# A change to a kernel

A Trainium2 kernel in Tile. Each change is traced through the code before it is run; then its result is given, and at the end why.

## The inputs

From the reference program:

~~~python
D_MODEL = 1024
BATCH = 1
SEQ = 512
DEPTH = 2
GRID_W = 64
CTX_LEN = 256
QBLOCK = 128
ROPE_THETA = 10000.0
NORM_EPS = 1e-6
NEG_INF = -1e30
DIFF_HEADS = 4
DIFF_QK_DIM = 32
DIFF_V_DIM = 64
SWA_Q_HEADS = 4
SWA_KV_HEADS = 2
SWA_HEAD_DIM = 64
WINDOW = 128
MLA_HEADS = 4
MLA_Q_RANK = 192
MLA_KV_RANK = 128
MLA_NOPE_DIM = 64
MLA_ROPE_DIM = 32
MLA_V_DIM = 64
GQA_Q_HEADS = 4
GQA_KV_HEADS = 2
GQA_HEAD_DIM = 64
FFN_DIM = 2816
CONV_WIDTH = 3
N_MOD = 6
DIFF_COLS = 4 * DIFF_HEADS * DIFF_QK_DIM + DIFF_HEADS * DIFF_V_DIM
SWA_COLS = (SWA_Q_HEADS + 2 * SWA_KV_HEADS) * SWA_HEAD_DIM
MLA_COLS = MLA_Q_RANK + MLA_KV_RANK + MLA_ROPE_DIM
GQA_COLS = (GQA_Q_HEADS + 2 * GQA_KV_HEADS) * GQA_HEAD_DIM
IN_COLS = DIFF_COLS + SWA_COLS + MLA_COLS + GQA_COLS
MIX_WIDTH = (DIFF_HEADS * DIFF_V_DIM + SWA_Q_HEADS * SWA_HEAD_DIM
             + MLA_HEADS * MLA_V_DIM + GQA_Q_HEADS * GQA_HEAD_DIM)
kernel_name = "hybrid_head_group_diffusion_trunk"
def setup_inputs(seed: int = 0) -> dict:
    key = jax.random.key(seed)
    keys = iter(jax.random.split(key, 32))
    L, D = DEPTH, D_MODEL
    def normal(shape, scale):
        return jax.random.normal(next(keys), shape, jnp.float32) * scale
    def gain(shape):
        return 1.0 + normal(shape, 0.05)
    return {
        "x": normal((BATCH, SEQ, D), 1.0),
        "c": normal((BATCH, D), 1.0),
        "ctx": normal((BATCH, CTX_LEN, D), 1.0),
        "c_ctx": normal((D,), 1.0),
        "w_mod": normal((L, D, N_MOD * D), 0.5 * D ** -0.5),
        "b_mod": normal((L, N_MOD * D), 0.01),
        "g_mix_pre": gain((L, D)),
        "g_mix_post": gain((L, D)),
        "g_ffn_pre": gain((L, D)),
        "g_ffn_post": gain((L, D)),
        "w_in": normal((L, D, IN_COLS), D ** -0.5),
        "diff_lam_q1": normal((L, DIFF_QK_DIM), 0.1),
        "diff_lam_k1": normal((L, DIFF_QK_DIM), 0.1),
        "diff_lam_q2": normal((L, DIFF_QK_DIM), 0.1),
        "diff_lam_k2": normal((L, DIFF_QK_DIM), 0.1),
        "diff_g_sub": gain((L, DIFF_V_DIM)),
        "swa_sink": normal((L, SWA_Q_HEADS), 1.0),
        "mla_g_q": gain((L, MLA_Q_RANK)),
        "mla_g_kv": gain((L, MLA_KV_RANK)),
        "mla_w_uq": normal((L, MLA_Q_RANK, MLA_HEADS * (MLA_NOPE_DIM + MLA_ROPE_DIM)), MLA_Q_RANK ** -0.5),
        "mla_w_ukv": normal((L, MLA_KV_RANK, MLA_HEADS * (MLA_NOPE_DIM + MLA_V_DIM)), MLA_KV_RANK ** -0.5),
        "gqa_g_q": gain((L, GQA_HEAD_DIM)),
        "gqa_g_k": gain((L, GQA_HEAD_DIM)),
        "w_out": normal((L, MIX_WIDTH, D), MIX_WIDTH ** -0.5),
        "ffn_w_up": normal((L, D, 2 * FFN_DIM), D ** -0.5),
        "ffn_conv_w": normal((L, CONV_WIDTH, 2 * FFN_DIM), CONV_WIDTH ** -0.5),
        "ffn_conv_b": normal((L, 2 * FFN_DIM), 0.01),
        "ffn_w_down": normal((L, FFN_DIM, D), FFN_DIM ** -0.5),
    }
def setup_inputs(seed=0):
    import zlib
    import numpy as np
    out = dict(_drawn_inputs(seed))
    spreads = {}
    factors = {'g_mix_pre': 2.896,
     'g_ffn_post': 2.824,
     'diff_lam_k1': 3.392,
     'diff_lam_q2': 6.309,
     'diff_lam_k2': 8.0,
     'diff_g_sub': 13.042,
     'swa_sink': 64.0,
     'mla_g_q': 8.0,
     'mla_g_kv': 6.954,
     'gqa_g_q': 8.0,
     'gqa_g_k': 8.0,
     'ffn_conv_b': 8.0}
    for name, (base, spread) in spreads.items():
        noise = np.random.default_rng([zlib.crc32(name.encode()), seed]).standard_normal(out[name].shape)
        drawn = base * np.exp(spread * noise) if base else spread * noise
        out[name] = jnp.asarray(drawn.astype(out[name].dtype))
    for name, factor in factors.items():
        out[name] = (out[name] * factor).astype(out[name].dtype)
    return out
~~~

## The kernel

This version passes the check below. Parts that the changes do not touch are left out, as marked.

~~~python
import math
from contextlib import ExitStack
import numpy as np
import concourse.bacc as bacc
import concourse.bass as bass
import concourse.tile as tile
from concourse import mybir
from concourse.bass_utils import run_bass_kernel_spmd
F32 = mybir.dt.float32
F32R = mybir.dt.float32r
AF = mybir.ActivationFunctionType
ALU = mybir.AluOpType
AX = mybir.AxisListType
PSUM = bass.MemoryType.PSUM
DRAM = bass.MemoryType.DRAM
P = 128
D = 1024
KD = D // P
S = 512
C = 256
T = S + C
GAP = 2
L = 2
FFN = 2816
NF = FFN // P
# ... lines 26 to 39 left out
def _in_cols():
# ... lines 41 to 57 left out
    vs = list(range(o1 + 384, o1 + 512)) + list(range(o3 + 384, o3 + 512))
# ... lines 59 to 73 left out
PC_LAYER = {}
# ... lines 75 to 80 left out
def _tables():
    pos = np.arange(S)
# ... lines 83 to 108 left out
def host_arrays(inp):
    f = {k: np.asarray(v) for k, v in inp.items()}
# ... lines 111 to 113 left out
    a["cv"] = np.broadcast_to(np.stack([f["c"][0], f["c_ctx"]])[None], (P, 2, D))
    tiles, (vd, vs) = _in_cols()
    wi = f["w_in"]
    a["win"] = np.stack([_ktiles(_take(wi, t)) for t in tiles], 1)
    a["winv"] = np.stack([_ktiles(_take(wi, t)) for t in (vd, vs)], 1)
    a["xn"] = np.concatenate([f["x"][0], f["ctx"][0]], 0).reshape(T // P, P, D)
    a["ct"] = np.stack([f["c"][0], f["c_ctx"]], 1).reshape(KD, P, 2).transpose(1, 0, 2)
    wm = f["w_mod"][0][:, :2 * D].reshape(KD, P, 2, 4, 256).transpose(3, 1, 0, 2, 4)
    a["wm0"] = wm[:, :, :, ::-1].reshape(4, P, KD, 512)
    wk = f["w_mod"][0].reshape(D, 6, D)[:, [2, 4, 3]].reshape(KD, P, 6, 512)
    a["wmk"] = wk.transpose(2, 1, 0, 3)
    a["wmod"] = f["w_mod"].reshape(L, D, 6, KD, P).transpose(0, 2, 3, 4, 1)
# ... lines 126 to 133 left out
    a["wout"] = f["w_out"].reshape(L, KD, P, D)
    a["wup"] = _ktiles(f["ffn_w_up"].reshape(L, D, 2 * NF, P).transpose(0, 2, 1, 3))
    a["wdn"] = f["ffn_w_down"].reshape(L, NF, P, D)
# ... lines 137 to 142 left out
    for l in range(L):
# ... lines 144 to 150 left out
        put("cb", l, _col(f["ffn_conv_b"][l]))
        put("gsub", l, f["diff_g_sub"][l][r % 64])
        put("gq", l, f["gqa_g_q"][l][d64])
        put("gk", l, f["gqa_g_k"][l][d64])
        mq = np.ones((P, 2), np.float32)
        mq[:, 0] = f["mla_g_q"][l][:128]
        mq[:64, 1] = f["mla_g_q"][l][128:]
        put("mq", l, mq)
        put("mkv", l, f["mla_g_kv"][l])
        put("sink", l, np.broadcast_to(f["swa_sink"][l][None], (P, 4)))
    a["pc"] = pc
    lam = np.stack([f["diff_lam_q1"], f["diff_lam_k1"], f["diff_lam_q2"], f["diff_lam_k2"]], 1)
    a["lam"] = np.broadcast_to(lam[None], (P,) + lam.shape)
    a["rope"], a["mask"], a["sel"] = _tables()
    a["ident"] = np.eye(P, dtype=np.float32)
    return {k: np.ascontiguousarray(v) for k, v in a.items()}
def _rot_cols_mla():
    out = []
    for half in range(2):
        for h in range(4):
            for ax in range(2):
                for i in range(8):
                    out.append(h * 96 + ax * 16 + half * 8 + i)
    return out
I32 = mybir.dt.int32
PB, PP = (5, 5), (3, 3)
ORDER = ("DQ0 DK0 Vd DQ1 late SK d0 ahead mask DK1 + SQ0 d1 GK Vs + d2 s0 + d3 GQ1 SQ1 + GQ0 s1 + s2 lam g0 + "
# ... lines 178 to 183 stand in the diff
        self.c = [pool.tile([P, KD, C + GAP], F32R, tag="hc", name="hc") for _ in range(2)]
    def seg(self, part, k, o, n):
        return self.x[part][:, k, o:o + n] if o < S else self.c[part][:, k, GAP + o - S:GAP + o - S + n]
    def gapped(self, part, k):
        return self.c[part][:, k]
class Prog:
    def __init__(self, tc, I, out, dump=None):
        self.tc, self.nc, self.I, self.out = tc, tc.nc, I, out
        self.dump = dump or {}
        self.ps = {}
    def pcc(self, l, name, j=0, n=1):
        o, _ = PC_LAYER[name]
        return self.pc[l][:, o + j:o + j + n]
    def split(self, src, hi, lo, eng):
        self.nc.scalar.activation(out=hi, in_=src, func=AF.Copy)
        n = src.shape[-1]
        step = 256 if eng is self.nc.gpsimd and len(src.shape) == 2 else n
        for o in range(0, n, step):
            c = slice(o, min(n, o + step)) if step < n else slice(None)
            a, b, d = (src[:, c], hi[:, c], lo[:, c]) if step < n else (src, hi, lo)
            eng.tensor_tensor(out=d, in0=a, in1=b.bitcast(F32), op=ALU.subtract)
    def weights(self, src, cols, pool=None, tags=("wh", "wl"), bufs=2, eng=None, raw="wr"):
        nc = self.nc
        raw = (self.wp if raw == "wr" else pool).tile([P, 1024], F32, tag=raw, bufs=3 if raw == "wr" else 2, name="wr")
        self.gate = nc.sync.dma_start(out=raw[:, :cols], in_=src)
        hi = (pool or self.wp).tile([P, 1024], F32R, tag=tags[0], bufs=bufs, name="wh")
        lo = (pool or self.wp).tile([P, 1024], F32R, tag=tags[1], bufs=bufs, name="wl")
        self.split(raw[:, :cols], hi[:, :cols], lo[:, :cols], eng or nc.gpsimd)
        return hi, lo
    def mm3(self, ps, lh, ll, rh, rl, first, last):
        mm = self.nc.tensor.matmul
        mm(ps, lh, rh, start=first, stop=False)
        mm(ps, lh, rl, start=False, stop=False)
        mm(ps, ll, rh, start=False, stop=last)
    def bank(self, tag):
        return self.ps[tag][0].tile([P, 512], F32, tag=tag, bufs=self.ps[tag][1], name=tag)
    def psum(self, st, name, **tags):
        p = st.enter_context(self.tc.tile_pool(name=name, bufs=1, space=PSUM, reuse_waits="tile"))
        self.ps.update({k: (p, v) for k, v in tags.items()})
    def wide(self, name, tag="A"):
        p, n = self.ps[tag]
        return p.tile([P, 1024], F32, tag=tag, bufs=n, name=name)
    def rsqrt(self, ss, n, inv):
        nc = self.nc
        v, y, w = (self.sp.tile([P, 12], F32, tag=t, bufs=2, name=t)[:, :n] for t in ("rs_v", "rs_y", "rs_w"))
        nc.vector.tensor_scalar(out=v, in0=ss, scalar1=inv, scalar2=EPS, op0=ALU.mult, op1=ALU.add)
        nc.vector.tensor_scalar(out=y.bitcast(I32), in0=v.bitcast(I32), scalar1=-0.5, scalar2=float(0x5F3759DF),
                                op0=ALU.mult, op1=ALU.add)
        nc.vector.tensor_scalar(out=v, in0=v, scalar1=-0.5, scalar2=None, op0=ALU.mult)
        for _ in range(3):
            if n == 1:
                nc.vector.scalar_tensor_tensor(out=w, in0=y, scalar=y, in1=v, op0=ALU.mult, op1=ALU.mult)
            else:
                nc.vector.tensor_tensor(out=w, in0=y, in1=y, op=ALU.mult)
                nc.vector.tensor_tensor(out=w, in0=w, in1=v, op=ALU.mult)
            nc.vector.scalar_tensor_tensor(out=y, in0=w, scalar=1.5, in1=y, op0=ALU.add, op1=ALU.mult)
        return y
    def bcast(self, cols, nt, tag):
        ps = self.bank(tag)
# ... lines 243 to 245 left out
    def run(self):
        tc, nc, I = self.tc, self.nc, self.I
        with ExitStack() as st:
            cp = st.enter_context(tc.tile_pool(name="const", bufs=1))
# ... lines 250 to 253 left out
            self.wp = st.enter_context(tc.tile_pool(name="wp", bufs=2))
            self.hp = st.enter_context(tc.tile_pool(name="hp", bufs=2))
            self.sp = st.enter_context(tc.tile_pool(name="small", bufs=2))
            self.dp = st.enter_context(tc.tile_pool(name="dram", bufs=1, space=DRAM))
            self.xs = self.dp.tile([T // P, P, D], F32, name="xs")
            self.ys = [self.dp.tile([KD, P, T], F32, name=f"ys{l}") for l in range(L)]
# ... lines 260 to 262 left out
    def layer(self, l, h):
        self.l, self.nb = l, PB[l]
        tc = self.tc
        tiles = [0, 1, 2, 3] if l == L - 1 else [4, 5, 0, 1, 2, 3]
        with ExitStack() as st:
            with tc.tile_pool(name=f"mixa{l}", bufs=1, reuse_waits="tile") as ma:
                with ExitStack() as s2:
                    self.psum(s2, f"psM{l}", A=2, pj=1, po=1, tp=2)
                    self.mq = s2.enter_context(tc.tile_pool(name=f"mixp{l}", bufs=1, reuse_waits="tile"))
                    if l == 0:
                        with tc.tile_pool(name="pre", bufs=1, reuse_waits="tile") as fp:
                            h = self.start(ma, fp)
                    self.mix(l, h, P * len(tiles), ma)
                self.psum(st, f"psD{l}", dn=2)
                with ExitStack() as s2:
                    self.psum(s2, f"psT{l}", tr=4)
                    h, up = self.wout(l, tiles, ma, s2.enter_context(tc.tile_pool(name=f"wo{l}", bufs=1, reuse_waits="tile")))
            with tc.tile_pool(name=f"ffn{l}", bufs=1, reuse_waits="tile") as fp:
                return self.ffn_main(l, tiles, fp, h, up)
    def start(self, ma, fp):
        nc, I, cp = self.nc, self.I, self.cp
# ... lines 284 to 312 left out
        def norm(o, n):
# ... lines 314 to 322 left out
            rs = self.rsqrt(ss[:, :n // P], n // P, 1.0 / D)
# ... lines 324 to 335 left out
        for c in range(4):
# ... lines 337 to 353 left out
            for k in (2 * c, 2 * c + 1):
                shift(k, 0, S)
            if c < 2:
                with self.tc.issue_after(self.gate.ins):
                    ws.append(self.weights(I["win"][0, (DQ0, DK0)[c]].rearrange("p k c -> p (k c)"), KD * P))
            if c == 1:
                norm(S, C)
        for k in range(KD):
            shift(k, S, C)
        self.early = ws
        return h
    def late(self):
        nc, I, cp = self.nc, self.I, self.cp
# ... lines 367 to 369 left out
        nc.sync.dma_start(out=self.sel, in_=I["sel"])
        self.lamv = cp.tile([P, L, 4, 32], F32, name="lamv")
        nc.sync.dma_start(out=self.lamv, in_=I["lam"])
        for l in range(1, L):
            nc.sync.dma_start(out=self.pc[l], in_=I["pc"][l])
        self.lam, self.gsub = [], []
        self.lams(0)
    def dump_hl(self, name, h, n):
        o = self.dump[name]
        for k in range(KD):
            for x in range(2):
                for a, b in ((0, S), (S, C)):
                    self.nc.gpsimd.dma_start(out=o[x * D + k * P:x * D + (k + 1) * P, a:a + b], in_=h.seg(x, k, a, b).bitcast(F32))
    def lams(self, l):
# ... lines 384 to 386 left out
        nc.vector.tensor_tensor(out=pr, in0=self.lamv[:, l, 0:4:2, :], in1=self.lamv[:, l, 1:4:2, :], op=ALU.mult)
        s = self.sp.tile([P, 2], F32, tag="ls", bufs=1, name="ls")
        nc.vector.tensor_reduce(out=s, in_=pr, axis=AX.X, op=ALU.add)
        nc.scalar.activation(out=s, in_=s, func=AF.Exp)
        lam = cp.tile([P, 1], F32, name=f"lam{l}")
        nc.vector.tensor_tensor(out=lam, in0=s[:, 0:1], in1=s[:, 1:2], op=ALU.subtract)
        nc.vector.tensor_scalar(out=lam, in0=lam, scalar1=li, scalar2=None, op0=ALU.add)
        self.lam.append(lam)
        g = cp.tile([P, 1], F32, name=f"gs{l}")
        nc.vector.tensor_scalar(out=g, in0=self.pcc(l, "gsub"), scalar1=1.0 - li, scalar2=None, op0=ALU.mult)
        self.gsub.append(g)
    def cond(self, fp):
        cb = [fp.tile([P, D], F32, name=f"cb{v}") for v in range(2)]
        for v in range(2):
            self.nc.sync.dma_start(out=cb[v], in_=self.I["cv"][:, v])
            self.nc.scalar.activation(out=cb[v], in_=cb[v], func=AF.Silu)
        return cb
    def mod_steps(self, fp, blocks, cb, bufs):
        nc = self.nc
        queue, todo = [], list(blocks)
        def load():
            if todo:
                raw = fp.tile([P, D], F32, tag="wm", bufs=bufs, name="wm")
                l, ch, f, _ = key = todo.pop(0)
                nc.sync.dma_start(out=raw, in_=self.I["wmod"][l, ch, f])
                queue.append((key, raw))
        def go():
            if not queue:
                return
            (l, ch, f, vs), raw = queue.pop(0)
            for v in vs:
                j = raw if v == vs[-1] else fp.tile([P, D], mybir.dt.bfloat16, tag="junk", bufs=1, name="junk")
                nc.vector.scalar_tensor_tensor(out=j, in0=raw, scalar=1.0, in1=cb[v], op0=ALU.mult, op1=ALU.mult,
                                               accum_out=self.mods[l][:, ch, f, v:v + 1])
            load()
            if f == KD - 1:
                m = self.mods[l][:, ch, :, 0:len(vs)]
                nc.vector.tensor_tensor(out=m, in0=m, in1=self.pcc(l, "bm", ch * KD, KD).unsqueeze(2).to_broadcast([P, KD, len(vs)]), op=ALU.add)
        for _ in range(bufs - 1):
            load()
        return go
    def mod_load(self, i, x):
        w = self.mq.tile([P, 4, 512], F32, tag="wk", bufs=2, name="wk")
        self.nc.sync.dma_start(out=w, in_=self.I["wmk"][i, :, 4 * x:4 * x + 4])
        return w
    def mod_rows(self, ps, w, x):
        for j in range(4):
            self.nc.tensor.matmul(ps[32 * j:32 * j + 32], self.ctz[:, 4 * x + j], w[:, j], start=x == 0, stop=x == 1, tile_position=(0, 32 * j))
    def mod_cols(self, ps, pool, tag):
        nc = self.nc
        row = pool.tile([P, 512], F32, tag="row", bufs=1, name="row")
        nc.scalar.activation(out=row, in_=ps, func=AF.Copy)
        mt = self.bank(tag)
        for j in range(4):
            nc.tensor.matmul(mt[:, 2 * j:2 * j + 2], row[:, j * P:(j + 1) * P], self.fold[:, 0:2], start=True, stop=True)
        return mt
    def mod_chunk(self, i, ws):
        ps = self.bank("tp")
        for x in range(2):
            self.mod_rows(ps, ws[x], x)
        mt = self.mod_cols(ps, self.mq, "tp")
        ch, f = (2, 4, 3)[i // 2], i % 2 * 4
# ... lines 449 to 455 stand in the diff
    def gates(self, l, kind, t, cg, pool, bufs):
        nc = self.nc
        v = t >= 4
        if v not in cg:
            c = self.sp.tile([P, KD], F32, tag="gate", bufs=2, name="gate")
            nc.vector.tensor_tensor(out=c, in0=self.mods[l][:, 2 if kind == "mix" else 5, :, int(v)],
                                    in1=self.pcc(l, "gmo" if kind == "mix" else "gfo", 0, KD), op=ALU.mult)
            dg = pool.tile([P, D], F32, tag="dgs", bufs=1, name="dgs").rearrange("p (k f) -> p k f", k=KD)
            nc.gpsimd.tensor_tensor(out=dg, in0=self.ident.unsqueeze(1).to_broadcast([P, KD, P]),
                                    in1=c.unsqueeze(2).to_broadcast([P, KD, P]), op=ALU.mult)
            cg[v] = pool.tile([P, D], F32, tag="cg", bufs=bufs, name="cg")
            for i in range(2):
                ps = self.bank("tr")
                nc.tensor.matmul(ps, self.onesp, dg[:, 4 * i:4 * i + 4].rearrange("p k f -> p (k f)"), start=True, stop=True)
                nc.scalar.activation(out=cg[v][:, i * 512:(i + 1) * 512], in_=ps, func=AF.Copy)
        return cg[v]
    def coefs(self, l, kind, tiles):
        c0, out = (0 if kind == "mix" else 3), {}
        for v in ((1, 0) if tiles[0] >= 4 else (0,)):
            sc = self.sp.tile([P, KD], F32, tag="coef", bufs=2, name="coef")
            self.nc.vector.scalar_tensor_tensor(out=sc, in0=self.mods[l][:, c0 + 1, :, v], scalar=1.0,
                                                in1=self.pcc(l, "gmp" if kind == "mix" else "gfp", 0, KD), op0=ALU.add, op1=ALU.mult)
            out[v] = (sc, self.mods[l][:, c0, :, v])
        return out
    def post_norm(self, y, cg, xsrc, dst, pool, eng):
        nc = self.nc
# ... lines 482 to 493 stand in the diff
        sc, sh = coef
        o = t * P if t < 4 else GAP + (t - 4) * P
        hi, lo = (a[:, :, o:o + P] for a in (h.x if t < 4 else h.c))
        for i in (0, 4):
            ps = self.bank("tr")
            m = pool.tile([P, 4, P], F32, tag="m", bufs=2, name="m")
            for k in range(4):
                nc.tensor.transpose(ps[:, k * P:(k + 1) * P], x[:, (i + k) * P:(i + k + 1) * P], self.ident)
            for k in range(4):
                src, a, b = ps[:, k * P:(k + 1) * P], sc[:, i + k:i + k + 1], sh[:, i + k:i + k + 1]
                if i:
                    nc.vector.tensor_scalar(out=m[:, k], in0=src, scalar1=a, scalar2=b, op0=ALU.mult, op1=ALU.add)
                else:
                    nc.scalar.activation(out=m[:, k], in_=src, func=AF.Identity, bias=b, scale=a)
            self.split(m, hi[:, i:i + 4], lo[:, i:i + 4], nc.vector if i else nc.gpsimd)
    def proj(self, l, m, h, n, mp, early=False, scale=1.0, sq=None):
        nc = self.nc
        hi, lo = self.early.pop(0) if early and self.early else self.weights(self.I["win"][l, m].rearrange("p k c -> p (k c)"), KD * P)
        wide = self.wide("pw") if early else None
        p = self.mq.tile([P, T], F32, tag="p", bufs=PP[self.l], name="p")
        for o, w in (((S, C), (0, S)) if l else ((0, S), (S, C))):
            if o >= n:
                continue
            ps = (self.bank("tp") if o else wide[:, :w]) if early else self.bank("pj")
            for k in range(KD):
                self.mm3(ps[:, :w], hi[:, k * P:(k + 1) * P], lo[:, k * P:(k + 1) * P],
                         h.seg(0, k, o, w), h.seg(1, k, o, w), k == 0, k == KD - 1)
            nc.scalar.activation(out=p[:, o:o + w], in_=ps[:, :w], func=AF.Copy if isinstance(scale, float) else AF.Identity, scale=scale)
# ... lines 522 to 524 left out
    def rope(self, p, tab, mp, rows=None):
        nc = self.nc
        ct, st = (self.ropet[:, 0], self.ropet[:, 1]) if tab == 64 else (self.ropet[:, 2], self.ropet[:, 3])
        u = self.mq.tile([P, T], F32, tag="u", bufs=1, name="u")[:, :S]
        if rows is None:
            nc.vector.tensor_tensor(out=u[0:64], in0=p[64:128, :S], in1=st[64:128], op=ALU.mult)
            nc.vector.tensor_tensor(out=u[64:128], in0=p[0:64, :S], in1=st[0:64], op=ALU.mult)
            a, b = 0, 128
        else:
            nc.vector.tensor_tensor(out=u[64:96], in0=p[96:128, :S], in1=st[96:128], op=ALU.mult)
            nc.vector.scalar_tensor_tensor(out=u[96:128], in0=p[64:96, :S], scalar=-1.0, in1=st[64:96], op0=ALU.mult, op1=ALU.mult)
            a, b = 64, 128
        nc.gpsimd.tensor_tensor(out=p[a:b, :S], in0=p[a:b, :S], in1=ct[a:b], op=ALU.mult)
        nc.vector.tensor_tensor(out=p[a:b, :S], in0=p[a:b, :S], in1=u[a:b], op=ALU.add)
    def hilo(self, p, n, mp, a=0, b=P):
        f = self.mq.tile([P, 2, T], F32R, tag="f", bufs=2, name="f")
        self.split(p[a:b, :n], f[a:b, 0, :n], f[a:b, 1, :n], self.nc.gpsimd)
        return f
    def scratch(self):
        return self.dp.tile([2, P, T], F32, tag="sc", bufs=16, name="sc")
    def op(self, mp):
        return mp.tile([P, 2, T], F32R, tag="op", bufs=4, name="op")
    def headnorm(self, p, n, g, selcol, mp, pattern, tag, ut):
        nc = self.nc
        nt = n // P
        sq = self.mb.tile([P, T], F32, tag=ut, bufs=self.nb, name="sq")
# ... lines 551 to 554 left out
        rs = self.rsqrt(ss[:, :2 * nt], 2 * nt, 1.0 / 64)
        self.spread(p, n, rs, g, pattern, mp, tag, ut)
    def spread(self, p, n, rs, g, pattern, mp, tag, ut):
        nc = self.nc
        nt = n // P
        le = (self.mq if ut == "u" else self.mb).tile([P, T], F32, tag=ut, bufs=1 if ut == "u" else self.nb, name="le")
        if pattern == 32:
            nc.gpsimd.tensor_copy(le[:, :n].rearrange("p (t x h j) -> p t x h j", x=2, h=2, j=32),
                                  rs.rearrange("p (t h) -> p t h", h=2).unsqueeze(2).unsqueeze(4).to_broadcast([P, nt, 2, 2, 32]))
        else:
            nc.gpsimd.tensor_copy(le[:, :n].rearrange("p (t j) -> p t j", j=64), rs.unsqueeze(2).to_broadcast([P, 2 * nt, 64]))
        for o, w in ((0, S), (S, C)):
            if o < n:
                rb = self.bcast(lambda t: le[:, o + t * P:o + (t + 1) * P], w // P, tag)
                nc.vector.scalar_tensor_tensor(out=p[:, o:o + w], in0=p[:, o:o + w], scalar=g, in1=rb[:, :w], op0=ALU.mult, op1=ALU.mult)
    def fullnorm(self, p, n, rs, g):
        for o, w in ((0, S), (S, C)):
            if o < n:
                rb = self.bcast(lambda t: rs[:, o // P + t:o // P + t + 1].to_broadcast([P, P]), w // P, "pj")
                self.nc.vector.scalar_tensor_tensor(out=p[:, o:o + w], in0=p[:, o:o + w], scalar=g, in1=rb[:, :w], op0=ALU.mult, op1=ALU.mult)
    def vweights(self, l, j):
        return [self.weights(self.I["winv"][l, j][:, 4 * i:4 * i + 4].rearrange("p k c -> p (k c)"), 1024,
                             eng=None if l or j else self.nc.vector) for i in range(2)]
    def vpair(self, ps, t0, ws, h):
        mm = self.nc.tensor.matmul
        for t in (t0, t0 + 1):
# ... lines 581 to 598 left out
    def vsplit(self, vt, t, ps):
        src = ps.rearrange("p (t d) -> p t d", d=64)
# ... lines 601 to 616 left out
    def rot(self, l, m, h, n, mp):
# ... lines 618 to 626 left out
        elif m == GK:
            p = self.proj(l, m, h, n, mp, sq=sq)
            rs = self.sums([(sq, P)], n, self.sel[:, 0:2], 64)
# ... lines 630 to 662 left out
        self.gate = self.nc.sync.dma_start(out=o[64:96, :, :n].bitcast(F32), in_=rs[:, a:a + 32, :n].rearrange("h r n -> r h n"))
        return o
    def softmax(self, mp, passes, qcol, keys, fac, sink=None, mask=None):
# ... lines 666 to 683 left out
        ps = full[:, base:base + nk]
        st = self.sp.tile([P, 4], F32, tag="st", bufs=8, name="st")
        mx, nm, rs, es = (st[:, i:i + 1] for i in range(4))
        if fac is None:
# ... lines 688 to 690 left out
            scale = 1.0
        else:
            scale, ns = fac
            nc.vector.tensor_reduce(out=mx, in_=ps[:, :nk], axis=AX.X, op=ALU.max)
            nc.vector.tensor_tensor(out=nm, in0=mx, in1=ns, op=ALU.mult)
        pt = self.mb.tile([P, T], F32, tag="P", bufs=self.nb, name="P")
# ... lines 697 to 732 left out
    def values(self, c, kts, pos, ptile, vt, vh, yrow, y):
# ... lines 734 to 737 left out
        for i in range(0, len(kts), 2):
            pair = kts[i:i + 2]
# ... lines 740 to 752 left out
        tmp = self.mb.tile([P, 256], F32, tag="to", bufs=1, name="to")[yrow:yrow + 64]
        dst = y[yrow:yrow + 64, c * 256:(c + 1) * 256]
# ... lines 755 to 763 left out
    def mix(self, l, h, TQ, mp):
        tc, nc, I = self.tc, self.nc, self.I
        with ExitStack() as st:
            self.mb = st.enter_context(tc.tile_pool(name=f"mixb{l}", bufs=1, reuse_waits="tile"))
# ... lines 768 to 773 left out
    def streams(self, l, h, TQ, mp, nsink):
# ... lines 775 to 789 left out
        ops = {}
        held = []
        def diff(hd):
# ... lines 793 to 797 left out
            def fin(yt=y["d"]):
# ... lines 799 to 817 left out
            return self.mb.tile([P, T], F32, tag="P", bufs=self.nb, name="yr")
# ... lines 819 to 841 left out
        def mask():
            raw = self.mq.tile([P, T], F32, tag="p", bufs=PP[self.l], name="mraw")
# ... lines 844 to 868 left out
        for _ in range(4):
# ... lines 870 to 879 left out
    def mla(self, l, h, TQ, mp, res):
        nc, I = self.nc, self.I
# ... lines 882 to 889 left out
        tmp = [self.hp.tile([P, KD * S], F32R, tag="hx", name="mt") for _ in range(2)]
# ... lines 891 to 911 left out
        for pr in range(2):
            m = slice(pr * P, (pr + 1) * P)
            res["k"].append(self.parts(lambda ps, o, w: self.mm3(ps[:, :w], wkh[:, m], wkl[:, m], kvh[:, o:o + w], kvl[:, o:o + w], True, True), T, mp))
        yield
        wqh, wql = self.weights(I["wuq"][l].rearrange("p k c -> p (k c)"), 768)
        def up(ps, o, w, m):
            for k in range(2):
                c = slice(k * 384 + m * P, k * 384 + (m + 1) * P)
                r = P if k == 0 else 64
                self.mm3(ps[:, :w], wqh[:r, c], wql[:r, c], cq[k][0][:r, o:o + w], cq[k][1][:r, o:o + w], k == 0, k == 1)
        qr = self.mq.tile([P, T], F32, tag="p", bufs=PP[self.l], name="qr")
        for o, w in ((0, S), (S, C)):
            if o < TQ:
                ps = self.bank("pj")
                up(ps, o, w, 2)
                nc.scalar.activation(out=qr[:, o:o + w], in_=ps[:, :w], func=AF.Copy)
        self.rope(qr, 32, mp)
        res["qr"] = self.rot_scratch(self.hilo(qr, TQ, mp), TQ, 0, 64, 64)
        res["q"] = [self.parts(lambda ps, o, w: up(ps, o, w, pr), TQ, mp) for pr in range(2)]
        yield
    def parts(self, make, n, mp):
        nc = self.nc
        f = self.mq.tile([P, 2, T], F32R, tag="f", bufs=2, name="f")
        for o, w in ((0, S), (S, C)):
            if o < n:
                ps = self.bank("pj")
                make(ps, o, w)
                self.split(ps[:, :w], f[:, 0, o:o + w], f[:, 1, o:o + w], nc.vector)
# ... lines 940 to 942 left out
    def token_mm(self, ps, ah, al, bh, bl, first, last):
        mm = self.nc.tensor.matmul
        for i, (a, b) in enumerate(((ah, bh), (ah, bl), (al, bh))):
            for c in (slice(0, 512), slice(512, 1024)):
                mm(ps[:, c], a, b[:, c], start=first and i == 0, stop=last and i == 2)
    order = (0, 1, 2, 3, 6, 7, 4, 5)
    def out_operands(self, l, mp, TQ, tag, stage):
# ... lines 950 to 952 left out
        for i in range(0, t.shape[1] // T, 2):
            k = self.order[len(self.yh)]
            self.yh[k] = hi, lo = [t[:, (i + x) * T:(i + x + 1) * T] for x in range(2)]
            raw = stage()
            self.nc.sync.dma_start(out=raw[:, :TQ], in_=self.ys[l][k][:, :TQ])
            self.split(raw[:, :TQ], hi[:, :TQ], lo[:, :TQ], self.nc.vector)
    def wout(self, l, tiles, ma, wop):
        nc, I = self.nc, self.I
        TQ = P * len(tiles)
        ws = dict(zip(self.order, self.wo))
        for j, k in enumerate(self.order[2:]):
            ws[k] = self.weights(I["wout"][l, k], D, wop, ("woh", "wol"), 6, nc.vector if j % 2 else None, "wr" if j < 2 else "xr")
        self.out_operands(l, ma, TQ, "v", lambda: wop.tile([P, D], F32, tag="x1", bufs=2, name="yr"))
        yh = self.yh
        h = Hidden(self.hp)
        if tiles[0] >= 4:
            for a in h.c:
                nc.gpsimd.memset(a[:, :, 0:GAP].bitcast(F32), 0.0)
        cg = {}
        coef = self.coefs(l, "ffn", tiles)
        pend = []
        pss = {}
        for i, t in enumerate(tiles):
            c = slice(t * P, (t + 1) * P)
            ts = tiles[:2] if i == 0 else tiles[i:i + 1] if i > 1 else ()
            for a in ts:
                pss[a] = self.wide("wo", "dn")
            for k, a in [(k, a) for k in self.order[:5] for a in ts] + [(k, a) for a in ts for k in self.order[5:]]:
                b = slice(a * P, (a + 1) * P)
                self.token_mm(pss[a], yh[k][0][:, b], yh[k][1][:, b], *ws[k], k == self.order[0], k == self.order[-1])
            ps = pss[t]
            x = wop.tile([P, D], F32, tag="x1", bufs=2, name="x1")
            g = self.gates(l, "mix", t, cg, wop, 1)
            rest = [f() for f in pend]
            self.post_norm(ps, g, (self.xs if l else I["xn"])[t], x, wop, nc.vector)
            nc.sync.dma_start(out=self.xs[t], in_=x)
            if f"xm{l}" in self.dump:
                nc.gpsimd.dma_start(out=self.dump[f"xm{l}"][c], in_=x)
            if t == tiles[-1]:
                s1, s2 = ((0, 2 * P), (2 * P, P)) if l == L - 1 else ((S, C), (0, 3 * P))
                up = [(m, self.wide("ue", "dn"), self.weights(I["wup"][l, m].rearrange("p k c -> p (k c)"), KD * P)) for m in (0, NF)]
                self.up_part(*up[0], h, s1)
            for f in rest:
                f()
            pend = [lambda x=x, t=t: self.pre_norm(x, t, coef[t >= 4], h, wop)]
        self.up_part(*up[0], h, s2)
        self.up_part(*up[1], h, s1)
        pend[0]()()
        self.up_part(*up[1], h, s2)
        return h, up
    def up_part(self, m, ps, w, h, *segs):
        hi, lo = w
        for o, n in segs:
# ... lines 1006 to 1026 stand in the diff
                        _, ps, w = early[0]
                        self.up_part(*early.pop(0), h, (3 * P, P))
                    else:
# ... lines 1030 to 1090 stand in the diff
        if not last:
            self.earlyv = self.vweights(l + 1, 0), {}
            raw = self.wp.tile([P, 1024], F32, tag="wr", bufs=3, name="vr")
            for i, t in enumerate((4, 0)):
                ps = self.wide("ve", "dn")[:, :512]
                self.vpair(ps, t, self.earlyv[0], hn)
                r = self.earlyv[1][t] = raw[:, i * 512:(i + 1) * 512]
                nc.scalar.activation(out=r, in_=ps, func=AF.Copy)
                if i == 0:
                    pend[0]()()
        su.close()
        return None if last else hn
def kernel(**inputs):
    arrays = host_arrays(inputs)
    nc = bacc.Bacc("TRN2", target_bir_lowering=False, num_devices=1, dynamic_dma_scratch_size=1024)
    I = {k: nc.dram_tensor(k, a.shape, mybir.dt.from_np(a.dtype), kind="ExternalInput").ap() for k, a in arrays.items()}
    out = nc.dram_tensor("out", [S // P, P, D], F32, kind="ExternalOutput").ap()
    with tile.TileContext(nc, schedule_with_timeline_sim=True) as tc:
        Prog(tc, I, out).run()
    r = run_bass_kernel_spmd(nc, [arrays], core_ids=[0])
    o = np.asarray(r.results[0]["out"])
    return o.reshape(1, S, D)
~~~

## The check

Each version is built for the chip and then run in the instruction-level simulator with its race detector on. The run must end, and the outputs must be finite and agree with the reference within bounds. A version can fail by a data race, a semaphore race, a deadlock, NaN or inf, wrong values, a read of memory that it has not written, or a refusal by the build. The simulator fills memory that was never written with NaN and refuses most reads of bytes that still belong to an earlier tile. Tile gives a tile its slot at its first write; tiles of one tag take their slots in the order in which the code first writes them, while other ready work may be reordered; a deadlock over slots is found when the kernel is built.

## Change 1, to the kernel above

~~~diff
--- before.py
+++ after.py
@@ -178,6 +178,8 @@
          "mla g1 s3 g2 g3 mla mla l0 l1 l2 out l3",
          "DQ0 Vd DK0 DK1 GQ0 mask Vs DQ1 SQ1 d0 SK d1 d2 GK GQ1 SQ0 d3 s0 s1 s2 mla mla g0 g1 g2 s3 mla out g3 "
          "l0 l1 l2 l3")
+def like(a, b):
+    return a.rearrange("p (a d) -> p a d", a=2) if len(b.shape) == 3 else a
 class Hidden:
     def __init__(self, pool):
         self.x = [pool.tile([P, KD, S], F32R, tag="hx", name="hx") for _ in range(2)]
@@ -449,7 +451,7 @@
         self.nc.vector.tensor_tensor(out=self.mods[0][:, ch, f:f + 4], in0=mt[:, :8].rearrange("p (f v) -> p f v", v=2),
                                      in1=self.pcc(0, "bm", ch * KD + f, 4).unsqueeze(2).to_broadcast([P, 4, 2]), op=ALU.add)
     def rms(self, src, pool):
-        junk = pool.tile([P, D], mybir.dt.bfloat16, tag="sj", bufs=1, name="sj")
+        junk = like(pool.tile([P, D], mybir.dt.bfloat16, tag="sj", bufs=1, name="sj"), src)
         ss = self.sp.tile([P, 1], F32, tag="ss", bufs=4, name="ss")
         self.nc.scalar.activation(out=junk, in_=src, func=AF.Square, accum_out=ss)
         return self.rsqrt(ss, 1, 1.0 / D)
@@ -482,12 +484,12 @@
         x = pool.tile([P, D], F32, tag="xr", bufs=2, name="xr")
         nc.sync.dma_start(out=x, in_=xsrc)
         rs = self.rms(y, pool)
-        nc.vector.scalar_tensor_tensor(out=dst, in0=y, scalar=rs, in1=cg, op0=ALU.mult, op1=ALU.mult)
-        eng.tensor_tensor(out=dst, in0=dst, in1=x, op=ALU.add)
+        nc.vector.scalar_tensor_tensor(out=dst, in0=y, scalar=rs, in1=like(cg, y), op0=ALU.mult, op1=ALU.mult)
+        eng.tensor_tensor(out=dst, in0=dst, in1=like(x, dst), op=ALU.add)
     def pre_norm(self, x, t, coef, h, pool):
         rs = self.rms(x, pool)
         xn = pool.tile([P, D], F32, tag="dgs", bufs=1, name="xn")
-        self.nc.scalar.activation(out=xn, in_=x, func=AF.Copy, scale=rs)
+        self.nc.scalar.activation(out=like(xn, x), in_=x, func=AF.Copy, scale=rs)
         return lambda: self.by_feature(xn, t, coef, h, pool)
     def by_feature(self, x, t, coef, h, pool):
         nc = self.nc
@@ -1006,21 +1008,79 @@
             for k in range(KD):
                 hh, hl = (h.gapped(x, k) if o == S else h.seg(x, k, o, n) for x in range(2))
                 self.mm3(ps[:, o:o + hh.shape[1]], hi[:, k * P:(k + 1) * P], lo[:, k * P:(k + 1) * P], hh, hl, k == 0, k == KD - 1)
+    PLACE = dict(zip((1, 3, 4, 7, 2, 5, 6), range(7)))
+    def operand(self, j, pair, tmp, fp, ntp):
+        nc = self.nc
+        (g1, g2), (w1, w2) = pair
+        a11, a21, a12, a22 = (g.rearrange("p (t h c) -> p t h c", h=2, c=P)[:, :, x] for g in (g1, g2) for x in range(2))
+        b11, b12, b21, b22 = (w[:, 512 * x:512 * x + 512] for w in (w1, w2) for x in range(2))
+        if j in (5, 7):
+            tmp["s"] = fp.tile([P, ntp, P], F32, tag="S", bufs=2, name="S")
+            tmp["t"] = fp.tile([P, 512], F32, tag="T", bufs=2, name="T")
+        s, t = tmp.get("s"), tmp.get("t")
+        def s_(x, y, op):
+            nc.vector.tensor_tensor(out=s, in0=x, in1=y, op=op)
+        def t_(x, y):
+            nc.gpsimd.tensor_tensor(out=t, in0=x, in1=y, op=ALU.subtract)
+        if j == 5:
+            s_(a21, a22, ALU.add)
+            t_(b12, b11)
+        elif j == 6:
+            s_(s, a11, ALU.subtract)
+            t_(b22, t)
+        elif j == 3:
+            s_(a12, s, ALU.subtract)
+        elif j == 4:
+            t_(t, b21)
+        elif j == 7:
+            s_(a11, a21, ALU.subtract)
+            t_(b22, b12)
+        x = {1: a11, 2: a12, 4: a22}.get(j, s)
+        w = {1: b11, 2: b21, 3: b22}.get(j, t)
+        ah, al = (fp.tile([P, ntp, P], F32R, tag=n, bufs=4, name=n) for n in ("ah", "al"))
+        bh, bl = (fp.tile([P, 512], F32R, tag=n, bufs=4, name=n) for n in ("bh", "bl"))
+        self.split(x, ah, al, nc.vector)
+        self.split(w, bh, bl, nc.gpsimd)
+        return ah, al, bh, bl
+    def product(self, j, pairs, tmps, fp, ntp, acc, first):
+        nc = self.nc
+        ops = [self.operand(j, p, t, fp, ntp) for p, t in zip(pairs, tmps)]
+        for t0 in range(0, ntp, 2):
+            n = min(2, ntp - t0)
+            ps = self.wide("dn", "dn")
+            for x in range(n):
+                t = t0 + x
+                for i, (ah, al, bh, bl) in enumerate(ops):
+                    self.mm3(ps[:, 512 * x:512 * x + 512], ah[:, t], al[:, t], bh, bl, i == 0, i == len(ops) - 1)
+            y = acc[:, self.PLACE[j], 512 * t0:512 * (t0 + n)]
+            if first:
+                nc.scalar.activation(out=y, in_=ps[:, :512 * n], func=AF.Copy)
+            else:
+                nc.vector.tensor_tensor(out=y, in0=y, in1=ps[:, :512 * n], op=ALU.add)
+    def combine(self, acc):
+        v = {j: acc[:, p] for j, p in self.PLACE.items()}
+        for out, x, y, op in ((6, 6, 1, ALU.add), (1, 1, 2, ALU.add), (7, 7, 6, ALU.add), (3, 3, 6, ALU.add), (3, 3, 5, ALU.add),
+                              (4, 7, 4, ALU.subtract), (7, 7, 5, ALU.add)):
+            self.nc.vector.tensor_tensor(out=v[out], in0=v[x], in1=v[y], op=op)
     def ffn_main(self, l, tiles, fp, h, early):
         nc, I = self.nc, self.I
         last = l == L - 1
         W = S if last else T + GAP
-        acc = {t: fp.tile([P, D], F32, tag="x", bufs=6, name="acc") for t in tiles}
-        sizes = [3, 3, 4, 4, 4, 4]
+        N = S if last else T
+        ntp = N // 256
+        acc = fp.tile([P, 7, ntp * 512], F32, name="acc")
+        sizes = [4, 4, 4, 4, 4, 2]
         i = 0
         todo = None
         pend = []
+        work = []
         su = ExitStack()
         self.psum(su, f"psA{l}", A=2)
         up = su.enter_context(self.tc.tile_pool(name=f"up{l}", bufs=1, reuse_waits="tile"))
         for gi, sz in enumerate(sizes):
             gt, dw = [], []
-            for i in range(i, i + sz):
+            fin = gi == len(sizes) - 1
+            for n, i in enumerate(range(i, i + sz)):
                 uv = []
                 for m in (i, NF + i):
                     if early:
@@ -1030,61 +1090,73 @@
                         ps = self.wide("up")
                         w = self.weights(I["wup"][l, m].rearrange("p k c -> p (k c)"), KD * P)
                         self.up_part(m, ps, w, h, *(((0, S),) if last else ((S, C), (0, S))))
-                    u = up.tile([P, T + GAP], F32, tag="ut", bufs=4, name="ut")
+                    u = up.tile([P, T + GAP], F32, tag="ut", bufs=4 if last else 3, name="ut")
                     nc.scalar.activation(out=u[:, :W], in_=ps[:, :W], func=AF.Identity, bias=self.pcc(l, "cb", m), scale=self.pcc(l, "w1", m))
                     nc.vector.scalar_tensor_tensor(out=u[:, 1:W], in0=ps[:, 0:W - 1], scalar=self.pcc(l, "w0", m), in1=u[:, 1:W],
                                                    op0=ALU.mult, op1=ALU.add)
                     nc.vector.scalar_tensor_tensor(out=u[:, 0:W - 1], in0=ps[:, 1:W], scalar=self.pcc(l, "w2", m), in1=u[:, 0:W - 1],
                                                    op0=ALU.mult, op1=ALU.add)
                     uv.append(u)
+                    for _ in range((2, 1)[len(uv) - 1] if n < 2 or not fin else 7):
+                        if work:
+                            work.pop(0)()
                 a, v = uv
                 nc.scalar.activation(out=a[:, :W], in_=a[:, :W], func=AF.Silu)
-                nc.vector.tensor_tensor(out=a[:, :W], in0=a[:, :W], in1=v[:, :W], op=ALU.mult)
-                gh = fp.tile([P, T + GAP], F32R, tag="gh", bufs=5, name="gh")
-                gl = fp.tile([P, T + GAP], F32R, tag="gl", bufs=5, name="gl")
-                self.split(a[:, :W], gh[:, :W], gl[:, :W], nc.gpsimd)
-                gt.append((gh, gl))
-                dw.append(self.weights(I["wdn"][l, i], 1024, fp, ("dh", "dl"), 4))
+                g = fp.tile([P, N], F32, tag="gr", bufs=6, name="gr")
+                nc.vector.tensor_tensor(out=g[:, :S], in0=a[:, :S], in1=v[:, :S], op=ALU.mult)
+                if not last:
+                    nc.vector.tensor_tensor(out=g[:, S:], in0=a[:, S + GAP:W], in1=v[:, S + GAP:W], op=ALU.mult)
+                raw = fp.tile([P, 1024], F32, tag="dr", bufs=4, name="dr")
+                self.gate = nc.sync.dma_start(out=raw, in_=I["wdn"][l, i])
+                if fin:
+                    gh, gl = (fp.tile([P, N], F32R, tag="gr", bufs=6, name="gp") for _ in range(2))
+                    self.split(g, gh, gl, nc.gpsimd)
+                    dh, dl = (fp.tile([P, 1024], F32R, tag="dr", bufs=4, name="dp") for _ in range(2))
+                    self.split(raw, dh, dl, nc.gpsimd)
+                    gt.append((gh, gl))
+                    dw.append((dh, dl))
+                else:
+                    gt.append(g)
+                    dw.append(raw)
                 if l == 0:
                     with self.tc.issue_after(self.gate.ins):
                         if todo is None:
                             cb = self.cond(up)
                             order = [(0, 5, (0, 1)), (1, 1, (0, 1)), (1, 0, (0, 1))] + [(1, ch, (0,)) for ch in (2, 3, 4, 5)]
-                            todo = self.mod_steps(up, [(y, ch, f, vs) for y, ch, vs in order for f in range(KD)], cb, 6)
+                            todo = self.mod_steps(up, [(y, ch, f, vs) for y, ch, vs in order for f in range(KD)], cb, 2)
                         for _ in range(3):
                             todo()
             i += 1
-            fin = gi == len(sizes) - 1
-            if fin:
-                su.close()
-                self.psum(su, f"psU{l}", tr=4)
-                up = su.enter_context(self.tc.tile_pool(name=f"fin{l}", bufs=1, reuse_waits="tile"))
-                cg = {}
-                for t in tiles:
-                    self.gates(l, "ffn", t, cg, up, 2)
-                if not last:
-                    hn = Hidden(self.hp)
-                    coef = self.coefs(l + 1, "mix", tiles)
+            while work:
+                work.pop(0)()
+            if not fin:
+                pairs = [((gt[x], gt[x + 1]), (dw[x], dw[x + 1])) for x in range(0, sz, 2)]
+                tmps = [{} for _ in pairs]
+                work = [lambda j=j, p=pairs, t=tmps, f=gi == 0: self.product(j, p, t, fp, ntp, acc, f) for j in (1, 2, 5, 6, 3, 4, 7)]
+                continue
+            self.combine(acc)
+            su.close()
+            self.psum(su, f"psU{l}", tr=4)
+            up = su.enter_context(self.tc.tile_pool(name=f"fin{l}", bufs=1, reuse_waits="tile"))
+            cg = {}
+            for t in tiles:
+                self.gates(l, "ffn", t, cg, up, 2)
+            if not last:
+                hn = Hidden(self.hp)
+                coef = self.coefs(l + 1, "mix", tiles)
             for t in tiles:
                 ps = self.wide("dn", "dn")
-                o = t * P + (GAP if t >= 4 else 0)
+                o = t * P
                 for k in range(sz):
                     self.token_mm(ps, gt[k][0][:, o:o + P], gt[k][1][:, o:o + P], *dw[k], k == 0, k == sz - 1)
-                y = acc[t]
-                if gi == 0:
-                    nc.scalar.activation(out=y, in_=ps, func=AF.Copy)
-                else:
-                    nc.vector.tensor_tensor(out=y, in0=y, in1=ps, op=ALU.add)
-                if not fin:
-                    continue
+                y = acc[:, t % 2 * 2:t % 2 * 2 + 2, t // 2 * 512:t // 2 * 512 + 512]
+                nc.vector.tensor_tensor(out=y, in0=y, in1=like(ps, y), op=ALU.add)
                 self.post_norm(y, cg[t >= 4], self.xs[t], y, up, nc.vector if t == tiles[-1] else nc.gpsimd)
-                if f"xf{l}" in self.dump:
-                    nc.gpsimd.dma_start(out=self.dump[f"xf{l}"][t * P:(t + 1) * P], in_=y)
                 if last:
-                    nc.sync.dma_start(out=self.out[t], in_=y)
+                    nc.sync.dma_start(out=like(self.out[t], y), in_=y)
                     continue
                 if t < 4:
-                    nc.sync.dma_start(out=self.xs[t], in_=y)
+                    nc.sync.dma_start(out=like(self.xs[t], y), in_=y)
                 for f in pend:
                     f()()
                 pend = [lambda y=y, t=t: self.pre_norm(y, t, coef[t >= 4], hn, up)]
~~~

### Trace

1. Hunks in order.
 - `like(a, b)`: a new helper that views `[P, 1024]` as `[P, 2, 512]` when `b` is 3-D.
 - `rms`, `post_norm`, `pre_norm`: `junk`, `cg`, `x`, `xn` pass through `like`; no new buffer.
 - `PLACE`, `operand`, `product`, `combine`: seven products per pair of k tiles. Tags `S`, `T` (bufs 2), `ah`, `al`, `bh`, `bl` (bufs 4), PSUM tag `dn`.
 - `ffn_main` head: `acc` becomes one tile `[P, 7, ntp*512]`; `sizes = [4, 4, 4, 4, 4, 2]`; `work` list.
 - Inner loop: `ut` bufs 3 or 4, tag `gr` (bufs 6) and `dr` (bufs 4) replace `gh`, `gl`, `dh`, `dl`; `wm` bufs 6 to 2.
 - Tail: `continue` for early groups, `combine`, then the final group by `token_mm` and a sum into a view of `acc`.

2. `like` callers. In `wout` the source `ps` and `x` are 2-D, so `like` returns its argument. In the final group `y` is `acc[:, a:a+2, b:b+512]`, shape `[P, 2, 512]`; `junk`, `cg`, `x` and `xn` become the same shape, and `like(ps, y)` splits the wide PSUM tile at its bank boundary. `by_feature` receives `xn` 2-D. Partition stays dim 0 throughout. The stores use `like(self.out[t], y)` and `like(self.xs[t], y)`, matching shapes. Closed.

3. Is the algebra right? `g1` gives a11 (even token tile) and a21 (odd), `g2` gives a12 and a22; `w1` gives b11, b12 and `w2` gives b21, b22. Calls go 1, 2, 5, 6, 3, 4, 7.
 - 5: S=a21+a22, T=b12-b11.
 - 6: S-a11, T=b22-T.
 - 3: S=a12-S, with b22.
 - 4: a22 with T-b21.
 - 7: fresh S=a11-a21, T=b22-b12.

 These are the seven Winograd products. `combine`: v6=P1+P6; v1=P1+P2=C11; v7=v6+P7; v3=P3+v6+P5=C12; v4=v7-P4=C21; v7=v7+P5=C22. `PLACE` puts 1, 3, 4, 7 at 0..3, and `t % 2 * 2` selects (C11, C12) or (C21, C22). For t=5: indices 2:4, columns 1024:1536, inside `ntp*512`=1536. Values close.

4. PSUM in `product`. Layer 0: ntp=3, so t0=0 with n=2 and t0=2 with n=1. Each `mm3` output is 512 fp32, one bank; `start` is true only for the first pair's first matmul in that bank. Two pairs accumulate in turn. The Trainium skill's page on PSUM says a first matmul clears its whole bank; no other open group shares that bank. `dn` takes 2×2 banks and `A` 2×2, eight in all. GpSimd in `t_` and `split(w, ...)` touches only SBUF. First use of `acc` is `activation(out=y)` when `first`, in all seven planes and every column. Closed.

5. `S`, `T`, `ah`: two pairs take two `S` slots at j=5. At j=7 the new `S` waits on the split of j=3 and the new `T` on the split of j=4, both earlier. Four `ah` slots hold two products' two pairs. Closed.

6. `gr` in ordinary groups. A group holds four tiles until product 7. The next group takes the fifth and sixth at n=0 and n=1; by then products 1,2,5 and 6,3,4 are written in the code, and product 7 is popped after the first `ut` of n=2. The seventh `gr` is written after that. Closed.

7. `dr` in ordinary groups, four slots. At n=0 of the next group `dma_start(out=raw, ...)` wants a fifth `dr`, while the old weights are read until product 7 (`t_(b22, b12)`), which comes in the code at n=2. Is this a cycle? Products 6, 3, 4, 7 need old `gr`, old `dr`, `S`, `T`, `ah`, `dn`; none reads the new `raw`. The `issue_after(self.gate.ins)` edges hold only `wm` and `cb` loads behind that DMA, and the products read neither. Ready work may be reordered past a waiting load, so product 7 runs and the slots come free. A stall, not a cycle.

8. `dr` in the final group, sz=2, i=20 and 21. `fin` holds for both trips, so each makes three tiles of tag `dr`: `raw`, `dh`, `dl`. After product 7 of group 4 all four slots are free.
 - i=20: raw20 in slot 0, dh20 in slot 1, dl20 in slot 2.
 - i=21: raw21 in slot 3.
 - `self.split(raw, dh, dl, nc.gpsimd)` for i=21: the activation writes dh21, which takes slot 0 once the split of raw20 is done.
 - The subtract then writes `lo`, dl21. It needs a fifth live tile: dh20, dl20, raw21, dh21 occupy all four.

9. Can one of the four leave before dl21 is written?
 - raw21: `eng.tensor_tensor(out=d, in0=a, in1=b.bitcast(F32), op=ALU.subtract)` reads it in each 256-column chunk while writing dl21. Its release waits on those writes.
 - dh21: read by the same subtract, and by `token_mm` with k=1.
 - dh20 and dl20: read by `token_mm(ps, gt[k][0][...], gt[k][1][...], *dw[k], ...)` with k=0 for every t in `tiles`. With `dn` bufs 2, the k=0 matmuls of the first two tiles can run. The third tile needs a `dn` slot, freed only after the first tile's `token_mm` with k=1, which reads dl21, and the sum and norm from it. Layer 0 has six tiles and layer 1 has four, so dh20 and dl20 never come free first.

 Reordering cannot help: every release hangs on dl21's own write, and no tile of tag `dr` is shared in place. This is a cycle over slots.

10. The same count for `gr`, bufs 6: gh20, gl20, g21, gh21, gl21 is five live at peak, plus g20 released after its split. That fits, and group 4's four tiles leave after product 7, which does not read the final group. The shortage is in `dr` only.

11. Space, layer 0, bytes per partition. `fp`: acc 43008, gr 18432, dr 16384, S 3072, T 4096, ah and al 12288, bh and bl 16384, total 113664. Upper pool: ut 9240, cb 8192, wm 8192, junk 2048, total 27672. That is 141336 against 88144+47136=135280 before, growth 6056. With `wp` at 28672 and the hidden tiles at 49280 the sum is 219288 plus constants and small tiles whose declarations are largely left out; a full total cannot be formed. The old sum of 213232 already exceeded 208 KiB, and `dynamic_dma_scratch_size=1024` asks for a small scratch, so the limit is above that. A refusal for space stays possible but is not shown.

12. Weighing. The products, the places and the views are consistent. The sure fault is the final group's `dr` tag: five tiles must be live together and four slots exist, on every schedule and in both layers. The scheduler should find no instruction that can free a slot for dl21, and the build should stop with a deadlock. A space refusal is the lesser alternative.

Verdict before the run: it deadlocks (chance of passing: 4 in 100).

### Result

The version deadlocked.

~~~text
DeadlockException: Deadlock detected!
Tile coef_15395 (needed by I-15396, InstTensorScalarPtr from kernel.py::478) is waiting for a slot of tag 'coef' (without tag= or offset=, a tile's tag is its name) of pool 'small' (bufs=2); all of that tag's slots are held by coef_10889, coef_10891.
Tile dp_10794 (needed by I-10796, InstTensorTensor from kernel.py::206) is waiting for a slot of tag 'dr' of pool 'ffn0' (bufs=4); all of that tag's slots are held by dp_10522, dp_10523, dp_10793, dr_10785.
Tile xr_11014 (needed by I-11015, InstDMACopy from kernel.py::485) is waiting for a slot of tag 'xr' (without tag= or offset=, a tile's tag is its name) of pool 'fin0' (bufs=2); all of that tag's slots are held by xr_10907, xr_10940.
Tile dn_11000 (needed by I-11001, InstMatmult from kernel.py::949) is waiting for a slot of tag 'dn' (without tag= or offset=, a tile's tag is its name) of pool 'psD0' (bufs=2); all of that tag's slots are held by dn_10893, dn_10926.
If the tiles on a line above must be live at the same time, raise bufs= for their tag or give some of them another tag.
  line 1180, in kernel: with tile.TileContext(nc, schedule_with_timeline_sim=True) as tc:
~~~

## Trying a fix

Steps 8 and 9 found it: dp_10794 is dl21, and dp_10522, dp_10523, dp_10793 and dr_10785 are dh20, dl20, dh21 and raw21 on the four `dr` slots of ffn0. The `xr`, `dn` and `coef` waits follow. A fifth place is needed; `wr` supplies it.

~~~diff
--- before.py
+++ after.py
@@ -1107,14 +1107,12 @@
                 if not last:
                     nc.vector.tensor_tensor(out=g[:, S:], in0=a[:, S + GAP:W], in1=v[:, S + GAP:W], op=ALU.mult)
-                raw = fp.tile([P, 1024], F32, tag="dr", bufs=4, name="dr")
-                self.gate = nc.sync.dma_start(out=raw, in_=I["wdn"][l, i])
                 if fin:
                     gh, gl = (fp.tile([P, N], F32R, tag="gr", bufs=6, name="gp") for _ in range(2))
                     self.split(g, gh, gl, nc.gpsimd)
-                    dh, dl = (fp.tile([P, 1024], F32R, tag="dr", bufs=4, name="dp") for _ in range(2))
-                    self.split(raw, dh, dl, nc.gpsimd)
                     gt.append((gh, gl))
-                    dw.append((dh, dl))
+                    dw.append(self.weights(I["wdn"][l, i], 1024, fp, ("dr", "dr"), 4))
                 else:
+                    raw = fp.tile([P, 1024], F32, tag="dr", bufs=4, name="dr")
+                    self.gate = nc.sync.dma_start(out=raw, in_=I["wdn"][l, i])
                     gt.append(g)
                     dw.append(raw)
~~~

The final group now keeps four `dr` tiles, the two splits, in four slots, and its raw weights pass through the existing three `wr` slots of `wp`, so no space is added. Those raw tiles wait for product 7 to free old `dr` slots, but product 7 reads no `wr` tile, so no cycle closes. `gr` still peaks within six. What remains is a fault after this deadlock, such as a view refused by the build or values outside the bounds. Chance of passing: 77 in 100.

The patched version passed the check.

The run confirms that the printed `dr` deadlock is gone and that no other fault hid behind it in the build or the simulator; the patched version was not run on a chip. The patch cures the fault and keeps the seven products. It moves the final group's raw weights out of the `dr` slots; they now share the three `wr` slots with the `wup` loads. The try says that those raw tiles wait for product 7; their loads need only a `wr` slot, and it is the writes of the split halves into `dr` that wait for product 7.

## Why change 1 failed

The rule is the message's: tiles of one tag that must be live at the same time cannot outnumber its `bufs`. Before the change the halves had tags of their own, `dh` and `dl` with `bufs=4`, enough for the largest group of four, and the raw tile lay in `wr`, so it took no slot from them.

On a chip. The build stops while the instructions are being ordered, so no program exists and nothing reaches a chip.

The trace in hindsight. Steps 8 and 9 decided it, and the verdict held. Step 7 called the ordinary groups "A stall, not a cycle"; the patched version leaves their `dr` use as it was and passes, which bears this out. It also settles the space doubt of step 11: the patch adds no slot and widens none, and the patched version builds. Two details are false, and neither changes the verdict. Step 9 says that a `dn` slot waits for "the sum and norm from it": only the sum reads `ps`, since `post_norm` takes `y`, a view of `acc`. Step 6 says that a group holds four `gr` tiles until product 7: product 7 reads only `a11` and `a21`, both from `g1`, so each pair's `g2` is last read by product 4. Step 10 repeats this for group 4's four tiles.

To carry over. When a change puts more kinds of tile on one tag, such as split halves beside their raw tile, count all the tiles of that tag that must be live together, over every trip whose tiles a later reader still needs, against that tag's `bufs`.
